# A change to a kernel

A Trainium2 kernel in raw Bass. Each change is traced through the code before it is run; then its result is given, and at the end why.

## The inputs

From the reference program:

~~~python
D_MODEL = 1024
BATCH = 1
SEQ = 256
DEPTH = 2
MEM_LEN = 256
D_FF = 2816
LN_EPS = 1e-5
RMS_EPS = 1e-6
ROPE_THETA = 10000.0
DEEPNORM_ALPHA = (2 * DEPTH) ** 0.25
DEEPNORM_BETA = (8 * DEPTH) ** -0.25
Q_BLOCK = 128
NEG_INF = -1e30
N_BRANCHES = 4
GMLP_CHUNK = 128
GMLP_GROUPS = 4
GMLP_WIDTH = 512
GMLP_GROUP_DIM = GMLP_WIDTH // GMLP_GROUPS
CONV_WIDTH = 512
CONV_K = 3
MLA_HEADS = 8
MLA_Q_RANK = 256
MLA_KV_RANK = 128
MLA_NOPE = 64
MLA_ROPE = 32
MLA_V = 64
NSA_HEADS = 8
NSA_KV_GROUPS = 2
NSA_HPG = NSA_HEADS // NSA_KV_GROUPS
NSA_DIM = 64
NSA_KV_WIDTH = NSA_KV_GROUPS * NSA_DIM
CMP_BLOCK = 32
CMP_STRIDE = 16
SLC_BLOCK = 64
SLC_TOPK = 8
WINDOW = 512
XATTN_HEADS = 4
XATTN_DIM = 128
IN_SPLITS = (GMLP_WIDTH, GMLP_WIDTH,
             CONV_WIDTH, CONV_WIDTH, CONV_WIDTH,
             MLA_Q_RANK, MLA_KV_RANK, MLA_ROPE,
             NSA_HEADS * NSA_DIM) + (NSA_KV_WIDTH,) * 6 + (NSA_HEADS * 3,) + (D_MODEL,) * N_BRANCHES
IN_WIDTH = sum(IN_SPLITS)
def setup_inputs(seed=0):
    out = dict(first_inputs(seed))
    for name, value in second_inputs(seed + 1).items():
        if name != "x":
            out[name + "_2"] = value
    return out
def setup_inputs(seed=0):
    import zlib
    import numpy as np
    out = dict(_drawn_inputs(seed))
    spreads = {}
    factors = {'b_in': 5.232,
     'gmlp_ln_g': 8.0,
     'gmlp_ln_b': 8.0,
     'gmlp_bs': 8.0,
     'mla_qnorm_g': 8.0,
     'mla_kvnorm_g': 8.0,
     'nsa_pe_k': 25.384,
     'nsa_pe_v': 8.0,
     'ple_norm_2': 14.339,
     'gla_gate_bias_2': 3.507,
     'gla_head_norm_2': 3.908,
     'lru_conv_b_2': 3.083,
     'lru_ba_2': 64.0,
     'lru_bx_2': 42.167,
     'hgrn_lb_logits_2': 8.0,
     'hgrn_head_norm_2': 2.842}
    for name, (base, spread) in spreads.items():
        noise = np.random.default_rng([zlib.crc32(name.encode()), seed]).standard_normal(out[name].shape)
        drawn = base * np.exp(spread * noise) if base else spread * noise
        out[name] = __import__('jax').numpy.asarray(drawn.astype(out[name].dtype))
    for name, factor in factors.items():
        out[name] = (out[name] * factor).astype(out[name].dtype)
    return out
~~~

## The kernel

This version passes the check below. Parts that the changes do not touch are left out, as marked.

~~~python
from contextlib import ExitStack
import numpy as np
import concourse.bass as bass
from concourse import mybir
P = 128
F32 = mybir.dt.float32
F32R = mybir.dt.float32r
BF16 = mybir.dt.bfloat16
ACT = mybir.ActivationFunctionType
ALU = mybir.AluOpType
AX = mybir.AxisListType
D = 1024
T = 256
DC = D // P
TT = T // P
FF = 2816
FC = FF // P
DEPTH = 2
ALPHA = float((2 * DEPTH) ** 0.25)
LN_EPS, RMS_EPS = 1e-5, 1e-6
# ... lines 21 to 23 left out
Z_U, Z_V, Z_CB, Z_CC, Z_CH, Z_N = 14, 18, 22, 26, 30, 34
Z_GATES = 4 * DC
# ... lines 26 to 31 left out
def count_blocks():
    ffn = 3 * FC
    first = (2 * ffn + Z_N + 3 + Z_GATES + 4 * 4 + DC
# ... lines 35 to 102 left out
    after = (p[None] > p[:, None]) * NEG
# ... lines 104 to 107 left out
class Tally:
    def __init__(self):
        self.n, self.it, self.per = {}, None, {}
    def value(self, key):
        v = self.n.get(key, 0)
        return v if self.it is None else self.it * self.per[key] + v
    def up(self, key, k=1):
        self.n[key] = self.n.get(key, 0) + k
        return self.value(key)
# ... lines 117 to 126 left out
def build_program(nc, stream, small, table, masks, mix_w, mix_b, wcmp, x_in, mem_in, p_in, out):
# ... lines 128 to 131 left out
    with ctx:
        def sb(name, shape, dt=F32):
            return ctx.enter_context(nc.sbuf_tensor(name, shape, dt))
        def sem(name):
# ... lines 136 to 139 left out
        X = sb("X", [P, DC, T])
        XH = sb("XH", [P, DC, T], F32R)
        XL = sb("XL", [P, DC, T], F32R)
        W8 = sb("W8", [P, DC, T])
        M = sb("M", [P, DC, T])
        Z = sb("Z", [P, Z_N, T])
        G = sb("G", [P, 2, DC, T])
        BH = sb("BH", [P, DC, T], F32R)
        BL = sb("BL", [P, DC, T], F32R)
# ... lines 149 to 159 left out
        S1 = sb("S1", [P, T])
        S2 = sb("S2", [P, 512])
        S3 = sb("S3", [P, 512])
        S4 = sb("S4", [P, 512])
# ... lines 164 to 175 left out
        Y = ctx.enter_context(nc.psum_tensor("Y", [P, 4, 512], F32))
# ... lines 177 to 179 left out
        chunk_ready = sem("chunk_ready")
        bank_taken = [sem(f"bank_taken{i}") for i in range(RING)]
        small_landed, x_landed, wcmp_landed = sem("small_landed"), sem("x_landed"), sem("wcmp_landed")
        mix_landed, in_landed = sem("mix_landed"), sem("in_landed")
        act_step, dve_step = sem("act_step"), sem("dve_step")
        dve_act, dve_pe, act_dve, act_pe = sem("dve_act"), sem("dve_pe"), sem("act_dve"), sem("act_pe")
        scores_ready, pt_ready, o_ready, o_taken, y_ready = (sem("scores_ready"), sem("pt_ready"), sem("o_ready"),
                                                             sem("o_taken"), sem("y_ready"))
        out_stored, pool_const = sem("out_stored"), sem("pool_const")
        def col(name, i=0, k=1):
            a = cols[name][0]
            return SM[:, a + i:a + i + k]
# ... lines 192 to 194 left out
        ONES, IDF = tab("ones"), tab("ident")
# ... lines 196 to 206 left out
        def nsa_unit(u):
# ... lines 208 to 210 left out
            return dict(q=Z[s, Z_Q + c, :], k=Z[s, k, :], v=lambda kt: VSW[:, 2 * br + kt, s], row=64 * g, width=64, c=c,
                        first=False, last=u % 4 == 3, opens=u % 4 == 0, gate=3 * (4 * g + c) + 1 + br, scale=0.125, full=False)
        def cross_unit(h):
            return dict(q=Z[:, 4 + h, :], k=Z[:, h, :], v=lambda kt: Z[:, 8 + 2 * kt:10 + 2 * kt, :].rearrange(
                "p a t -> p (a t)")[:, h * P:h * P + P], row=0, width=P, c=h, first=True, last=True, opens=True, gate=None,
                scale=P ** -0.5, full=True)
        block = ctx.enter_context(nc.Block())
        @block.sync
        def _(sp):
# ... lines 220 to 234 left out
        def _(pool):
            pool.memset(ZB[:, :], 0.0).then_inc(pool_const, 1)
            pool.memset(EPS[:, 0:1], LN_EPS).then_inc(pool_const, 1)
            pool.memset(EPS[:, 1:2], RMS_EPS).then_inc(pool_const, 1)
            pool.memset(EPS[:, 2:3], 1.0).then_inc(pool_const, 1)
            def low(j):
                r, s = j % RAW, j % SPLIT
                pool.tensor_tensor(wl[:, s, :], raw[:, r, :], wh[:, s, :].bitcast(F32), ALU.subtract).then_inc(lo_done, 1)
# ... lines 243 to 251 left out
        def _(pe):
            t = Tally()
            t.n.update(block=0, chunk=0)
            def claim():
                m = t.n["chunk"]
                t.up("chunk")
                b = m % RING
                if m >= RING:
                    pe.wait_ge(bank_taken[b], t.value(("round", b)))
                t.up(("round", b))
                return R[:, b, :]
# ... lines 263 to 266 left out
            def three(o, w, hi, lo, start, stop, begins=False, end=None):
# ... lines 268 to 272 left out
                if end is not None:
                    i.then_inc(end, 1)
            def dense(hi, lo, k_tiles=DC, ready=None):
                s = weights()
                for j in range(8 // k_tiles):
                    o = claim()
                    for k in range(k_tiles):
                        if ready is not None and j == 0:
                            ready(k)
                        a = (j * k_tiles + k) * P
                        three(o[:, 0:T], (slice(None), s, slice(a, a + P)), hi[:, k, :], lo[:, k, :], k == 0,
                              k == k_tiles - 1, begins=j == 0 and k == 0, end=chunk_ready if k == k_tiles - 1 else None)
            def tokens_major(hi, lo, per=2, tiles=DC):
                o = [claim(), claim()]
                for b in range(tiles // per):
                    s = weights()
                    for kk in range(per):
                        k = b * per + kk
                        for tt in range(TT):
                            last = k == tiles - 1
# ... lines 293 to 299 left out
                            if last:
                                i.then_inc(chunk_ready, 1)
            def from_dve(k=1):
                pe.wait_ge(dve_pe, t.up(dve_pe, k))
            def from_act(k=1):
                pe.wait_ge(act_pe, t.up(act_pe, k))
            def taken(m):
# ... lines 307 to 313 stand in the diff
                    dense(XH, XL, ready=ready)
                    dense(XH, XL)
                def down(f, end=None):
                    from_dve()
                    s = weights()
# ... lines 319 to 326 stand in the diff
                        up_pair()
                        down(j)
                    t.leave((FC - 2) // 4)
                up_pair()
                down(FC - 2)
                down(FC - 1, end=y_ready)
            def stats(n, wait):
                o = claim()
                for c in range(n[0]):
                    wait(c)
                    i = pe.matmul(o[:, 0:T], ONES, n[1](c), start=c == 0, stop=c == n[0] - 1, skip_group_check=True)
                i.then_inc(chunk_ready, 1)
            def norm(n, src, mean, wait=None):
# ... lines 340 to 345 stand in the diff
                    for tt in range(TT):
                        i = pe.matmul(S[:, tt * T:tt * T + T], a["q"][:, tt * P:tt * P + P], a["k"], start=True, stop=True,
                                      skip_group_check=True)
# ... lines 349 to 387 left out
            def mixer(l):
# ... lines 389 to 396 left out
                last = t.n["chunk"] - 1
                taken(last)
                for c in (Z_KS, Z_KW, Z_Q, Z_Q + 1, Z_Q + 2, Z_Q + 3):
                    pe.matmul(claim()[:, 0:T], tab("perm64"), Z[:, c, :], start=True, stop=True).then_inc(chunk_ready, 1)
# ... lines 401 to 403 left out
                i.then_inc(chunk_ready, 1)
# ... lines 405 to 409 left out
                i.then_inc(chunk_ready, 1)
# ... lines 411 to 421 left out
                for g in range(2):
# ... lines 423 to 425 left out
                    i.then_inc(chunk_ready, 1)
                from_dve()
                pe.matmul(claim()[:, 0:CMP], tab("perm64"), KC[:, 0, :], start=True, stop=True).then_inc(chunk_ready, 1)
                from_dve()
                pe.matmul(claim()[:, 0:P], tab("sel16", CMP), VCs[:, :], start=True, stop=True).then_inc(chunk_ready, 1)
                from_dve()
                for tt in range(TT):
                    for g in range(2):
# ... lines 434 to 439 left out
                        i.then_inc(chunk_ready, 1)
# ... lines 441 to 444 left out
                i.then_inc(chunk_ready, 1)
# ... lines 446 to 454 left out
                for tt in range(TT):
# ... lines 456 to 459 left out
                    pe.matmul(o, h, wl[sl], start=False, stop=True).then_inc(chunk_ready, 1)
                from_dve()
                pe.matmul(claim()[:, 0:T], tab("place", 64), S1[0:64, :], start=True, stop=True).then_inc(chunk_ready, 1)
                norm(4, lambda c: Z[:, Z_V + c, :], True, lambda c: None)
                from_dve(4)
                for tt in range(TT):
# ... lines 466 to 468 left out
                    i.then_inc(chunk_ready, 1)
                from_act(2)
                VT = W8[:, 4:8, :].rearrange("p (a b) t -> p a (b t)", a=2)
                for g in range(4):
                    o = claim()
                    a = g * P
                    for tt in range(TT):
                        c = slice(tt * P, tt * P + P)
                        pe.matmul(o[:, c], ONES[0:1, :], BSR[:, a:a + P], start=True, stop=False, skip_group_check=True)
                        i = pe.matmul(o[:, c], VT[:, tt, g * P:g * P + P], WS[:, g, :], start=False, stop=True,
                                      skip_group_check=True)
                    i.then_inc(chunk_ready, 1)
# ... lines 481 to 487 left out
                for u in range(0, 16, 4):
                    units[u]["before"] = lambda c=u // 4: pe.matmul(
                        Y[:, 3, 0:T], VCB[:, c, :], S4[:, 0:T], start=True, stop=False, skip_group_check=True)
                attention(units, lambda u: dense(XH, XL))
                for b in range(2):
# ... lines 493 to 516 stand in the diff
                    dense(XH, XL, ready=split_ready if j == 0 else None)
                taken(t.n["chunk"] - 1)
                gu = cols["gate_up"][0]
                for j in range(2):
                    pe.matmul(claim()[:, 0:T], SM[0:16, gu + j * P:gu + j * P + P], Z[0:16, c["lr"], :], start=True,
                              stop=True).then_inc(chunk_ready, 1)
# ... lines 523 to 528 left out
                i.then_inc(chunk_ready, 1)
# ... lines 530 to 532 left out
                for n in range(4):
# ... lines 534 to 538 left out
                    i.then_inc(chunk_ready, 1)
                from_dve()
                ST = Z[:, 30:34, :].rearrange("p n (c v) -> p n c v", c=2)
                for h in range(4):
# ... lines 543 to 546 left out
                    i.then_inc(chunk_ready, 1)
                for j in range(2):
                    o = claim()
                    from_act()
                    pe.matmul(o, ONES, W8[:, 2 * j:2 * j + 2, :].rearrange("p a t -> p (a t)"), start=True,
                              stop=True).then_inc(chunk_ready, 1)
                from_dve()
                s = weights()
                for j in range(8):
# ... lines 556 to 565 stand in the diff
                for _ in range(2):
                    tokens_major(XH, XL)
                KT = G[:, 0, :, :].rearrange("p (t c) k -> p t (c k)", t=2)
                V = G[:, 1, :, :].rearrange("p (t c) k -> p t (c k)", t=2)
                for tt in range(TT):
                    for b in range(2):
# ... lines 572 to 576 left out
                        i.then_inc(chunk_ready, 1)
                from_act()
                for n in range(4):
                    s = slice(64 * (n % 2), 64 * (n % 2) + 64)
                    for b in range(2):
                        o = claim()
                        for h in range(4):
                            k = slice((4 * b + h) * P, (4 * b + h) * P + P)
                            i = pe.matmul(o[:, h * P:h * P + P], KT[s, n // 2, k], V[s, n // 2, k], start=True, stop=True,
                                          skip_group_check=True)
                        i.then_inc(chunk_ready, 1)
# ... lines 588 to 592 left out
                    i.then_inc(y_ready, 1)
                for j in range(4):
                    o = claim()
                    from_act()
# ... lines 597 to 637 stand in the diff
            t = Tally()
            t.n.update(hi=0, chunk=0, begun=1)
            def split_next():
                n = t.n["hi"]
                if t.it is None and n >= NB:
                    return
                act.wait_ge(raw_landed[n % RAW], t.up(("raw", n % RAW), 16))
                if n >= SPLIT:
                    act.wait_ge(block_begun, t.up("begun"))
                t.up("hi")
                act.activation(wh[:, n % SPLIT, :], raw[:, n % RAW, :], ACT.Copy).then_inc(hi_done, 1)
            def step(i):
                i.then_inc(act_step, 1)
                act.wait_ge(act_step, t.up(act_step))
            def give_dve(i):
                i.then_inc(act_dve, 1)
                act.wait_ge(act_dve, t.up(act_dve))
            def give_pe(i):
                i.then_inc(act_pe, 1)
                act.wait_ge(act_pe, t.up(act_pe))
            def from_dve(k=1):
                act.wait_ge(dve_act, t.up(dve_act, k))
            def chunk():
                m = t.n["chunk"]
                act.wait_ge(chunk_ready, t.up("chunk"))
                t.up(("round", m % RING))
                return m, R[:, m % RING, :]
            def skip(k):
                for _ in range(k):
                    m = t.n["chunk"]
                    t.up("chunk")
                    t.up(("round", m % RING))
            def take(i, m, wait=True):
                i.then_inc(bank_taken[m % RING], 1)
                if wait:
                    act.wait_ge(bank_taken[m % RING], t.value(("round", m % RING)))
            def ffn():
                def hidden(j):
                    m, o = chunk()
                    give_dve(act.activation(EB[:, j % 2, :], o[:, 0:T], ACT.Tanh, scale=0.5))
                    skip(1)
                def pair(j):
                    split_next()
                    hidden(j)
                    split_next()
                pair(0)
                per = {"hi": BODY, "chunk": 8, "begun": BODY, act_dve: 4, **{("round", b): 2 for b in range(RING)},
                       **{("raw", r): 32 for r in range(RAW)}}
                with act.Fori(0, (FC - 2) // 4) as it:
                    t.enter(it, per)
                    for j in range(4):
                        pair(j + 1)
                        split_next()
                    t.leave((FC - 2) // 4)
                pair(FC - 1)
                split_next()
                split_next()
            def rstd(n, scale, eps, width=T):
                m, o = chunk()
                step(act.activation(S2[:, 0:width], o[:, 0:width], ACT.Ln, scale=scale, bias=EPS[:, eps:eps + 1]))
                give_dve(act.activation(S3[:, 0:width], S2[:, 0:width], ACT.Exp, scale=-0.5))
            def norm(n, src, mean, scale, eps, bias, hi):
                if mean:
                    skip(1)
                for c in range(n):
                    from_dve()
                    give_pe(act.activation(W8[:, c, :], src(c), ACT.Square))
                rstd(n, scale, eps)
                if hi is not None:
                    for c in range(n):
# ... lines 708 to 713 stand in the diff
                cuts = (0, 256, 512) if a["full"] else (0, 128, 384)
                for tt in range(TT):
                    i = act.activation(PR[:, b, cuts[tt]:cuts[tt + 1]], S[:, cuts[tt]:cuts[tt + 1]], ACT.Exp, scale=a["scale"],
                                       bias=nm[:, b, tt:tt + 1], accum_out=ls[:, b, tt:tt + 1])
# ... lines 718 to 729 left out
            def plain(dst, scale=1.0, wait=False):
                m, o = chunk()
                take(act.activation(dst, o[:, 0:T], ACT.Copy, scale=scale), m, wait)
            def mixer(l):
                def z(c):
                    split_next()
                    m, o = chunk()
                    take(act.activation(Z[:, c, :], o[:, 0:T], ACT.Identity, bias=col(f"b_in{l}", c)), m, wait=False)
# ... lines 738 to 770 left out
                for tt in range(TT):
                    m, o = chunk()
                    take(act.activation(VT[:, tt, :], o, ACT.Copy), m)
                    act.sem_inc(act_pe, 1)
                    t.up(act_pe)
                skip(4)
                def gate(b, c):
# ... lines 778 to 780 left out
                    take(act.activation(G[:, b % 2, c, :], o[:, 0:T], ACT.Tanh, scale=0.5, bias=NB_IN[:, j:j + 1]), m, wait=False)
# ... lines 782 to 786 left out
                attention([nsa_unit(u) for u in range(16)], lambda u: gate(2 + u // 8, u % 8))
                for _ in range(8):
                    split_next()
# ... lines 790 to 807 stand in the diff
                    take(act.activation(Z[:, 8 + 2 * tt:10 + 2 * tt, :].rearrange("p a t -> p (a t)"), o, ACT.Copy), m, wait=False)
                for c in range(4):
                    split_next()
                    m, o = chunk()
                    i = act.activation(Z[:, 4 + c, :], o[:, 0:T], ACT.Copy)
                    take(i, m)
# ... lines 814 to 822 stand in the diff
            def gla():
                c = mixer0_chunks()
                for j in range(c["n"]):
# ... lines 826 to 840 left out
                act.sem_inc(act_pe, 1)
# ... lines 842 to 860 left out
                act.sem_inc(act_dve, 1)
# ... lines 862 to 867 left out
                give_dve(act.activation(W8[:, 0:4, :], W8[:, 0:4, :], ACT.Exp, scale=0.5))
                from_dve()
                give_dve(act.activation(W8[:, 0:4, :], W8[:, 0:4, :], ACT.Tanh, scale=0.7978845608028654))
# ... lines 871 to 879 stand in the diff
                    plain(Z[:, j, :], 1.0 if 8 <= j < 16 else 0.5, wait=j == 23)
                act.sem_inc(act_dve, 1)
                t.up(act_dve)
# ... lines 883 to 900 left out
                act.sem_inc(act_pe, 1)
                t.up(act_pe)
                skip(8)
                act.wait_ge(y_ready, t.up(y_ready, 0) + 4)
# ... lines 905 to 908 left out
                for j in range(4):
                    rstd(1, 1.0 / 128, 1, 512)
                    from_dve()
# ... lines 912 to 920 stand in the diff
            give_pe(act.activation(CMSK[:, :, :].rearrange("p a b -> p (a b)"), Z[:, 1, P:T], ACT.Copy))
            act.wait_ge(pool_const, 4)
            for _ in range(SPLIT - 1):
                split_next()
            from_dve()
# ... lines 926 to 981 stand in the diff
            t.n.update(chunk=0)
            def step(i):
                i.then_inc(dve_step, 1)
                dve.wait_ge(dve_step, t.up(dve_step))
            def give_act(i):
                i.then_inc(dve_act, 1)
                dve.wait_ge(dve_act, t.up(dve_act))
            def give_pe(i):
                i.then_inc(dve_pe, 1)
                dve.wait_ge(dve_pe, t.up(dve_pe))
            def from_act(k=1):
                dve.wait_ge(act_dve, t.up(act_dve, k))
            def chunk():
                m = t.n["chunk"]
                dve.wait_ge(chunk_ready, t.up("chunk"))
                t.up(("round", m % RING))
                return m, R[:, m % RING, :]
            def skip(k):
                for _ in range(k):
                    m = t.n["chunk"]
                    t.up("chunk")
                    t.up(("round", m % RING))
            def take(i, m):
                i.then_inc(bank_taken[m % RING], 1)
                dve.wait_ge(bank_taken[m % RING], t.value(("round", m % RING)))
            def taken():
                m = t.n["chunk"] - 1
                dve.wait_ge(bank_taken[m % RING], t.value(("round", m % RING)))
            tt_, ts_, stt = dve.tensor_tensor, dve.tensor_scalar, dve.scalar_tensor_tensor
            def ffn(scale):
                def hidden(j):
                    b = j % 2
                    e, h = EB[:, b, :], HID[:, b, :]
                    from_act()
                    m, o = chunk()
                    take(stt(e, e, 1.0, o[:, 0:T], ALU.add, ALU.mult), m)
                    m, o = chunk()
                    take(stt(h, e, 0.5 * scale, o[:, 0:T], ALU.mult, ALU.mult), m)
                    step(dve.tensor_copy(HH[:, b, :], h))
                    give_pe(tt_(HL[:, b, :], h, HH[:, b, :].bitcast(F32), ALU.subtract))
                hidden(0)
                with dve.Fori(0, (FC - 2) // 4) as it:
                    t.enter(it, {"chunk": 8, dve_step: 4, dve_pe: 4, act_dve: 4, **{("round", b): 2 for b in range(RING)}})
                    for j in range(4):
                        hidden(j + 1)
                    t.leave((FC - 2) // 4)
# ... lines 1028 to 1053 stand in the diff
                    take(ts_(S1[:, :], o[:, 0:T], scale, None, ALU.mult), m)
                    for c in range(n):
                        give_act(tt_(src(c), src(c), S1[:, :], ALU.subtract))
                elif squares:
                    for c in range(n):
                        dve.sem_inc(dve_act, 1)
# ... lines 1060 to 1109 left out
            def mixer(l):
# ... lines 1111 to 1151 left out
                for tt in range(TT):
# ... lines 1153 to 1159 left out
                    dve.sem_inc(dve_act, 1)
# ... lines 1161 to 1168 left out
                dve.sem_inc(dve_pe, 1)
# ... lines 1170 to 1201 left out
                dve.sem_inc(dve_pe, 1)
                t.up(dve_pe)
                attention([mla_unit(h) for h in range(8)], lambda u: skip(2))
                dve.sem_inc(dve_pe, 1)
# ... lines 1206 to 1219 left out
                dve.sem_inc(dve_act, 1)
# ... lines 1221 to 1224 left out
                dve.sem_inc(dve_pe, 1)
                t.up(dve_pe)
                split(BH[:, 4:8, :], BL[:, 4:8, :], O[:, :, :])
                taken()
                merge(2)
                merge(3)
# ... lines 1231 to 1243 stand in the diff
                give_act(stt(e, x, -1.0, x, ALU.mult, ALU.max))
                step(ts_(x, x, 0.0, None, ALU.min))
                from_act()
                step(tt_(x, x, e, ALU.subtract))
            def gla():
# ... lines 1249 to 1273 left out
                dve.sem_inc(dve_pe, 1)
# ... lines 1275 to 1294 left out
                dve.sem_inc(dve_act, 1)
# ... lines 1296 to 1320 left out
                from_act()
                step(stt(w, w, 1.0, xg, ALU.add, ALU.mult))
                give_act(stt(Z[:, 18:22, :], Z[:, 26:30, :], 0.5, w, ALU.mult, ALU.mult))
# ... lines 1324 to 1330 stand in the diff
                skip(4)
                from_act()
                q, f = Z[:, 0:8, :], Z[:, 8:16, :]
# ... lines 1334 to 1349 left out
                for n in range(4):
# ... lines 1351 to 1362 left out
                    dve.sem_inc(dve_pe, 1)
# ... lines 1364 to 1369 left out
                from_act()
                g, o8 = Z[:, 16:24, :], Z[:, 24:32, :]
                step(stt(g, W8[:, :, :], 1.0, g, ALU.add, ALU.mult))
# ... lines 1373 to 1379 stand in the diff
            step(tt_(LB[:, 2, :], l0, l1, ALU.max))
            step(tt_(LB[:, 0, :], l1, LB[:, 2, :], ALU.subtract))
            give_act(tt_(LB[:, 1, :], l0, LB[:, 2, :], ALU.subtract))
# ... lines 1383 to 1385 left out
            step(tt_(LB[:, 0, :], LB[:, 0, :], LB[:, 2, :], ALU.mult))
            step(stt(LB[:, 1, :], LB[:, 1, :], 0.5, LB[:, 2, :], ALU.mult, ALU.mult))
            step(tt_(LB[:, 0, :], LB[:, 0, :], LB[:, 1, :], ALU.add))
# ... lines 1389 to 1440 stand in the diff
    run = lambda a, n: list(range(a, a + n))
    idx = []
    for a in (kc, vc, ks, vs, kw, vw):
# ... lines 1444 to 1570 left out
~~~

## The check

Each version is built for the chip and then run in the instruction-level simulator with its race detector on. The run must end, and the outputs must be finite and agree with the reference within bounds. A version can fail by a data race, a semaphore race, a deadlock, NaN or inf, wrong values, a read of memory that it has not written, or a refusal by the build. The simulator fills memory that was never written with NaN and refuses most reads of bytes that still belong to an earlier tile.

## Change 1, to the kernel above

~~~diff
--- before.py
+++ after.py
@@ -307,7 +307,7 @@
                 pe.wait_ge(bank_taken[m % RING], m // RING + 1)
             def split_ready(k):
                 from_dve()
-            def ffn(ready):
+            def ffn(ready, early=None):
                 for b in range(4):
                     pe.matmul(Y[:, b, :], ZB[:, 0:P], ZB[:, :], start=True, stop=False, skip_group_check=True)
                 def up_pair(ready=None):
@@ -319,8 +319,10 @@
                     for c in range(DC):
                         three(Y[:, c // 2, (c % 2) * T:(c % 2) * T + T], (slice(None), s, slice(c * P, c * P + P)),
                               HH[:, f % 2, :], HL[:, f % 2, :], False, False, begins=c == 0,
-                              end=end if c == DC - 1 else None)
+                              end=end if c % 2 == 1 else None)
                 up_pair(ready)
+                if early is not None:
+                    early()
                 with pe.Fori(0, (FC - 2) // 4) as it:
                     t.enter(it, {"block": BODY, "chunk": 8, dve_pe: 4, **{("round", b): 2 for b in range(RING)}})
                     for j in range(4):
@@ -340,6 +342,15 @@
                 if mean:
                     stats((n, src), wait)
                 stats((n, lambda c: W8[:, c, :]), lambda c: from_act())
+            def residual_norm(mean):
+                o = [(claim(), X)] if mean else []
+                o.append((claim(), W8))
+                for c in range(DC):
+                    from_act()
+                    for bank, src in o:
+                        i = pe.matmul(bank[:, 0:T], ONES, src[:, c, :], start=c == 0, stop=c == DC - 1, skip_group_check=True)
+                        if c == DC - 1:
+                            i.then_inc(chunk_ready, 1)
             def scores(u, a):
                 S = Y[:, u % 2, :]
                 if a["full"]:
@@ -493,24 +504,23 @@
                     from_dve()
                     for _ in range(4):
                         dense(BH[:, 4 * b:4 * b + 4, :], BL[:, 4 * b:4 * b + 4, :], k_tiles=4)
-                first = t.n["chunk"]
                 for c in range(DC):
                     dense(XH, XL, ready=split_ready if c == 0 else None)
-                return first
             def cross():
-                from_dve(DC + 1)
-                for _ in range(4):
+                from_dve()
+                for _ in range(2):
+                    dense(BH, BL)
+                residual_norm(True)
+                for _ in range(2):
                     dense(BH, BL)
                 tokens_major(BH, BL)
                 for c in range(4):
-                    dense(XH, XL)
+                    dense(XH, XL, ready=split_ready if c == 0 else None)
                 from_act()
                 attention([cross_unit(h) for h in range(4)], lambda u: None)
                 from_dve()
-                first = t.n["chunk"]
                 for _ in range(4):
                     dense(BH, BL, k_tiles=4)
-                return first
             def gla():
                 c = mixer0_chunks()
                 for j in range(c["n"]):
@@ -556,10 +566,8 @@
                     three(claim()[:, 0:T], (slice(None), s, slice(j * P, j * P + P)), BH[:, j % 4, :], BL[:, j % 4, :], True, True,
                           begins=j == 0, end=chunk_ready)
                 from_dve()
-                first = t.n["chunk"]
                 for _ in range(DC):
                     dense(BH, BL)
-                return first
             def hgrn():
                 for j in range(24):
                     dense(XH, XL, ready=split_ready if j == 0 else None)
@@ -597,41 +605,35 @@
                     pe.matmul(o, ONES, W8[:, 2 * j:2 * j + 2, :].rearrange("p a t -> p (a t)"), start=True,
                               stop=True).then_inc(chunk_ready, 1)
                 from_dve()
-                first = t.n["chunk"]
                 for _ in range(DC):
                     dense(BH, BL)
-                return first
             pe.wait_ge(small_landed, 48)
             pe.wait_ge(pool_const, 4)
             from_act()
-            xs = lambda c: X[:, c, :]
             first_split = lambda k: from_dve() if k == 0 else None
             ffn(first_split)
             for l in range(DEPTH):
-                norm(DC, xs, True, lambda c: from_dve())
-                first = mixer(l)
-                norm(DC, xs, True, lambda c, f=first: taken(f + c))
-                first = cross()
-                norm(DC, xs, True, lambda c, f=first: taken(f + c))
+                residual_norm(True)
+                mixer(l)
+                cross()
+                residual_norm(True)
                 ffn(split_ready)
-                norm(DC, xs, True, lambda c: from_dve())
+                residual_norm(True)
                 if l + 1 < DEPTH:
                     ffn(split_ready)
-            from_dve(DC)
             for l in range(DEPTH):
-                norm(DC, None, False)
+                residual_norm(False)
                 ffn(split_ready)
-                norm(DC, None, False)
+                residual_norm(False)
                 gla() if l == 0 else hgrn()
-                norm(DC, None, False)
-                ffn(split_ready)
-                norm(DC, None, False)
-                from_dve(DC + 1)
+                residual_norm(False)
+                ffn(split_ready, early=from_dve)
                 for _ in range(2):
-                    dense(BH, BL, k_tiles=2)
+                    dense(BH[:, 4:6, :], BL[:, 4:6, :], k_tiles=2)
+                residual_norm(False)
                 for c in range(DC):
-                    dense(XH, XL)
-            norm(DC, None, False)
+                    dense(XH, XL, ready=split_ready if c == 0 else None)
+            residual_norm(False)
             assert t.n["block"] == NB, (t.n["block"], NB)
         @block.scalar
         def _(act):
@@ -708,6 +710,27 @@
                         from_dve()
                         b = 0.0 if bias is None else bias(c)
                         give_dve(act.activation(hi[:, c, :], W8[:, c, :], ACT.Identity, bias=b))
+            def square(c):
+                from_dve()
+                act.activation(W8[:, c, :], X[:, c, :], ACT.Square).then_inc(act_pe, 1)
+                t.up(act_pe)
+            def residual_norm(mean, bias=None, hi=XH, beside=None):
+                skip(2 if mean else 1)
+                from_dve()
+                step(act.activation(S3[:, 0:T], S2[:, 0:T], ACT.Ln))
+                give_dve(act.activation(S3[:, 0:T], S3[:, 0:T], ACT.Exp, scale=-0.5))
+                if hi is None:
+                    return
+                for c in range(DC):
+                    from_dve()
+                    b = 0.0 if bias is None else bias(c)
+                    act.activation(hi[:, c, :], W8[:, c, :], ACT.Identity, bias=b).then_inc(act_dve, 1)
+                    t.up(act_dve)
+                    if beside is not None:
+                        beside(c)
+            def squares():
+                for c in range(DC):
+                    square(c)
             def softmax(u, a):
                 from_dve()
                 S, b = Y[:, u % 2, :], u % 2
@@ -790,18 +813,26 @@
                 skip(16)
                 for c in range(DC):
                     from_dve()
+                    if c == 0:
+                        act.dma_start(G[:, 0, :, :], mem_in).then_inc(in_landed, 16)
                     give_dve(act.activation(XH[:, c, :], M[:, c, :], ACT.Copy, scale=0.5))
-                act.dma_start(G[:, 0, :, :], mem_in).then_inc(in_landed, 16)
-                for _ in range(DC):
-                    split_next()
-                skip(DC)
-            def cross():
+                split_next()
+                split_next()
                 from_dve()
                 give_dve(act.activation(BH[:, :, :], G[:, 0, :, :], ACT.Copy))
-                for c in range(4):
+                for c in range(DC):
+                    if c >= 2:
+                        split_next()
+                    skip(1)
+                    square(c)
+            def cross(bias):
+                for c in range(2):
                     split_next()
                     plain(Z[:, c, :])
-                for _ in range(4):
+                residual_norm(True, bias, beside=lambda c: split_next() if c in (1, 3, 5) else None)
+                for c in range(2, 4):
+                    plain(Z[:, c, :])
+                for _ in range(3):
                     split_next()
                 for tt in range(TT):
                     m, o = chunk()
@@ -814,9 +845,11 @@
                 act.sem_inc(act_pe, 1)
                 t.up(act_pe)
                 attention([cross_unit(h) for h in range(4)], lambda u: None)
-                for _ in range(4):
+                for k in range(4):
                     split_next()
-                skip(DC)
+                    skip(2)
+                    square(2 * k)
+                    square(2 * k + 1)
             def logsig_parts(e, n):
                 step(act.activation(e, e, ACT.Exp, scale=-1.0))
                 give_dve(act.activation(e, e, ACT.Ln, bias=EPS[:, 2:3]))
@@ -871,9 +904,10 @@
                 from_dve()
                 step(act.activation(BH[:, 0:4, :], O[:, :, :], ACT.Copy))
                 give_dve(act.activation(BH[:, 4:8, :], Z[:, 18:22, :], ACT.Copy))
-                for _ in range(DC):
+                for c in range(DC):
                     split_next()
-                skip(DC)
+                    skip(1)
+                    square(c)
             def hgrn():
                 for j in range(24):
                     split_next()
@@ -912,9 +946,10 @@
                 give_dve(act.activation(W8[:, :, :], Z[:, 16:24, :], ACT.Tanh))
                 from_dve()
                 give_dve(act.activation(BH[:, :, :], Z[:, 24:32, :], ACT.Copy))
-                for _ in range(DC):
+                for c in range(DC):
                     split_next()
-                skip(DC)
+                    skip(1)
+                    square(c)
             act.wait_ge(small_landed, 48)
             step(act.activation(CAUS[:, :], Z[:, 0:2, :].rearrange("p a t -> p (a t)")[:, 0:3 * P], ACT.Copy))
             step(act.activation(IDB[:, :], IDF, ACT.Copy))
@@ -926,56 +961,54 @@
             give_dve(act.activation(LB[:, 0:2, :], LB[:, 0:2, :], ACT.Exp))
             act.wait_ge(x_landed, 16)
             give_dve(act.activation(XH[:, :, :], X[:, :, :], ACT.Copy))
-            xs = lambda c: X[:, c, :]
             ffn()
-            t.up(y_ready)
             for l in range(DEPTH):
-                ln = lambda i: norm(DC, xs, True, 1.0 / D, 0, lambda c: col(f"ln{i}_b{l}", c), XH)
-                ln(1)
+                bias = lambda i: lambda c: col(f"ln{i}_b{l}", c)
+                squares()
+                residual_norm(True, bias(1))
                 act.dma_start(WC[:, :, :], wcmp[l]).then_inc(wcmp_landed, 16)
                 act.dma_start(WS[:, :, :], mix_w[l]).then_inc(mix_landed, 16)
                 act.dma_start(BSR, mix_b[l]).then_inc(mix_landed, 16)
                 mixer(l)
-                ln(2)
-                cross()
-                ln(3)
+                cross(bias(2))
+                residual_norm(True, bias(3))
                 ffn()
-                t.up(y_ready)
-                if l + 1 < DEPTH:
-                    ln(4)
-                else:
-                    norm(DC, xs, True, 1.0 / D, 0, None, None)
+                squares()
+                residual_norm(True, bias(4), XH if l + 1 < DEPTH else None)
                 if l + 1 < DEPTH:
                     ffn()
-                    t.up(y_ready)
+            squares()
             for l in range(DEPTH):
-                rms = lambda: norm(DC, xs, False, 1.0 / D, 1, None, XH)
-                rms()
+                residual_norm(False)
                 ffn()
-                t.up(y_ready)
-                rms()
+                squares()
+                residual_norm(False)
                 gla() if l == 0 else hgrn()
-                rms()
                 act.dma_start(G[:, 0, 0:2, :], p_in[l]).then_inc(in_landed, 16)
+                residual_norm(False)
+                from_dve()
+                give_dve(act.activation(BH[:, 4:6, :], G[:, 0, 0:2, :], ACT.Copy))
                 ffn()
-                t.up(y_ready)
-                rms()
-                from_dve()
-                give_dve(act.activation(BH[:, 0:2, :], G[:, 0, 0:2, :], ACT.Copy))
-                for j in range(2):
-                    split_next()
-                    for i in range(4):
-                        plain(M[:, 4 * j + i, :], wait=True)
+                split_next()
+                for i in range(4):
+                    plain(M[:, i, :], wait=True)
+                squares()
+                split_next()
+                for i in range(4, 8):
+                    plain(M[:, i, :], wait=True)
+                residual_norm(False)
                 for c in range(DC):
                     split_next()
                     m, o = chunk()
                     take(act.activation(W8[:, c, :], o[:, 0:T], ACT.Tanh, scale=0.5), m)
                     act.sem_inc(act_dve, 1)
                     t.up(act_dve)
-            norm(DC, xs, False, 1.0 / D, 1, None, None)
-            from_dve()
-            act.dma_start(out, X[:, :, :]).then_inc(out_stored, 16)
-            act.wait_ge(out_stored, 16)
+                squares()
+            residual_norm(False, hi=None)
+            for c in range(0, DC, 2):
+                from_dve(2)
+                act.dma_start(out[:, c:c + 2, :], X[:, c:c + 2, :]).then_inc(out_stored, 16)
+            act.wait_ge(out_stored, 16 * (DC // 2))
         @block.vector
         def _(dve):
             t = Tally()
@@ -1028,26 +1061,72 @@
                 hidden(FC - 1)
             def ybank(c):
                 return Y[:, c // 2, (c % 2) * T:(c % 2) * T + T]
-            def add_y(alpha, give):
-                dve.wait_ge(y_ready, t.up(y_ready))
+            def tell(sem, i):
+                i.then_inc(sem, 1)
+                t.up(sem)
+            def add_y(alpha):
                 for c in range(DC):
-                    give(stt(X[:, c, :], X[:, c, :], alpha, ybank(c), ALU.mult, ALU.add))
-            def add_chunks(alpha, signal_act=False):
+                    if c % 2 == 0:
+                        dve.wait_ge(y_ready, t.up(y_ready))
+                    tell(dve_act, stt(X[:, c, :], X[:, c, :], alpha, ybank(c), ALU.mult, ALU.add))
+            def add_chunks(alpha):
                 for c in range(DC):
                     m, o = chunk()
                     take(stt(X[:, c, :], X[:, c, :], alpha, o[:, 0:T], ALU.mult, ALU.add), m)
-                    if signal_act:
-                        dve.sem_inc(dve_act, 1)
-                        t.up(dve_act)
+                    dve.sem_inc(dve_act, 1)
+                    t.up(dve_act)
+            def residual_norm(mean, gain, bias=None, last=False):
+                v, w, y = S2[:, 0:T], S4[:, T:T + T], S3[:, 0:T]
+                if mean:
+                    m, o = chunk()
+                    take(ts_(S1[:, :], o[:, 0:T], 1.0 / D, None, ALU.mult), m)
+                    step(tt_(w, S1[:, :], S1[:, :], ALU.mult))
+                    m, o = chunk()
+                    take(stt(v, o[:, 0:T], 1.0 / D, w, ALU.mult, ALU.subtract), m)
+                    give_act(ts_(v, v, 0.0, LN_EPS, ALU.max, ALU.add))
+                    for c in range(DC):
+                        i = tt_(X[:, c, :], X[:, c, :], S1[:, :], ALU.subtract)
+                        step(i) if c == DC - 1 else tell(dve_step, i)
+                    from_act()
+                else:
+                    m, o = chunk()
+                    take(ts_(v, o[:, 0:T], 1.0 / D, RMS_EPS, ALU.mult, ALU.add), m)
+                    dve.sem_inc(dve_act, 1)
+                    t.up(dve_act)
+                    from_act()
+                step(tt_(w, y, y, ALU.mult))
+                step(stt(w, w, -0.5, v, ALU.mult, ALU.mult))
+                step(stt(y, w, 1.5, y, ALU.add, ALU.mult))
+                if last:
+                    for c in range(DC):
+                        if not mean:
+                            tell(dve_act, stt(X[:, c, :], X[:, c, :], gain(c), y, ALU.mult, ALU.mult))
+                            continue
+                        step(stt(W8[:, c, :], X[:, c, :], gain(c), y, ALU.mult, ALU.mult))
+                        tell(dve_act, ts_(X[:, c, :], W8[:, c, :], bias(c), None, ALU.add))
+                    return
+                ahead = 2
+                for c in range(DC + ahead):
+                    if c < DC:
+                        tell(dve_act, stt(W8[:, c, :], X[:, c, :], gain(c), y, ALU.mult, ALU.mult))
+                    if c >= ahead:
+                        k = c - ahead
+                        from_act()
+                        tell(dve_pe, stt(XL[:, k, :], W8[:, k, :], bias(k) if mean else 0.0, XH[:, k, :].bitcast(F32), ALU.add,
+                                         ALU.subtract))
+                if mean:
+                    for c in range(DC):
+                        i = ts_(X[:, c, :], W8[:, c, :], bias(c), None, ALU.add)
+                        step(i) if c == DC - 1 else tell(dve_step, i)
+                dve.wait_ge(dve_pe, t.value(dve_pe))
             def sharpen(scale, eps, width=T):
                 from_act()
                 m, o = chunk()
                 y, v, w = S3[:, 0:width], S2[:, 0:width], S4[:, 0:width] if width > T else S4[:, T:T + width]
                 take(ts_(v, o[:, 0:width], scale, eps, ALU.mult, ALU.add), m)
                 step(tt_(w, y, y, ALU.mult))
-                step(tt_(w, w, v, ALU.mult))
-                step(ts_(w, w, -0.5, 1.5, ALU.mult, ALU.add))
-                step(tt_(y, y, w, ALU.mult))
+                step(stt(w, w, -0.5, v, ALU.mult, ALU.mult))
+                step(stt(y, w, 1.5, y, ALU.add, ALU.mult))
             def norm(n, src, mean, scale, eps, gain, bias, hi, lo, squares=False, dst=None):
                 if mean:
                     m, o = chunk()
@@ -1231,13 +1310,16 @@
                 for c in range(DC):
                     from_act()
                     give_pe(stt(XL[:, c, :], M[:, c, :], 0.5, XH[:, c, :].bitcast(F32), ALU.mult, ALU.subtract))
-            def cross():
                 dve.wait_ge(in_landed, t.up(in_landed, 16))
                 dve.sem_inc(dve_act, 1)
                 t.up(dve_act)
                 from_act()
                 give_pe(tt_(BL[:, :, :], G[:, 0, :, :], BH[:, :, :].bitcast(F32), ALU.subtract))
-                skip(10)
+                add_chunks(ALPHA)
+            def cross(gain, bias):
+                skip(2)
+                residual_norm(True, gain, bias)
+                skip(8)
                 attention([cross_unit(h) for h in range(4)], lambda u: None)
                 split(BH[:, 0:4, :], BL[:, 0:4, :], O[:, :, :])
             def logsig(x, e, big):
@@ -1324,7 +1406,7 @@
                 from_act()
                 step(tt_(BL[:, 0:4, :], O[:, :, :], BH[:, 0:4, :].bitcast(F32), ALU.subtract))
                 give_pe(tt_(BL[:, 4:8, :], Z[:, 18:22, :], BH[:, 4:8, :].bitcast(F32), ALU.subtract))
-                add_chunks(1.0, signal_act=True)
+                add_chunks(1.0)
             def hgrn():
                 skip(24)
                 from_act()
@@ -1373,7 +1455,7 @@
                 give_act(tt_(o8, o8, g, ALU.mult))
                 from_act()
                 give_pe(tt_(BL[:, :, :], o8, BH[:, :, :].bitcast(F32), ALU.subtract))
-                add_chunks(1.0, signal_act=True)
+                add_chunks(1.0)
             dve.wait_ge(x_landed, 16)
             dve.wait_ge(small_landed, 48)
             l0, l1 = col("lb0", 0, DC), col("lb1", 0, DC)
@@ -1389,52 +1471,44 @@
             step(ts_(LB[:, 2, :], LB[:, 1, :], -1.0, None, ALU.mult))
             from_act()
             give_pe(tt_(XL[:, :, :], X[:, :, :], XH[:, :, :].bitcast(F32), ALU.subtract))
-            xs = lambda c: X[:, c, :]
             ffn(0.5)
             for l in range(DEPTH):
-                ln = lambda i: norm(DC, xs, True, 1.0 / D, LN_EPS, lambda c: col(f"ln{i}_g{l}", c),
-                                    lambda c: col(f"ln{i}_b{l}", c), XH, XL)
-                add_y(ALPHA, give_pe)
-                ln(1)
+                gain = lambda i: lambda c: col(f"ln{i}_g{l}", c)
+                bias = lambda i: lambda c: col(f"ln{i}_b{l}", c)
+                add_y(ALPHA)
+                residual_norm(True, gain(1), bias(1))
                 mixer(l)
+                cross(gain(2), bias(2))
                 add_chunks(ALPHA)
-                ln(2)
-                cross()
-                add_chunks(ALPHA)
-                ln(3)
+                residual_norm(True, gain(3), bias(3))
                 ffn(0.5)
-                add_y(ALPHA, give_pe)
-                if l + 1 < DEPTH:
-                    ln(4)
-                else:
-                    norm(DC, xs, True, 1.0 / D, LN_EPS, lambda c: col(f"ln4_g{l}", c), lambda c: col(f"ln4_b{l}", c), None, None)
+                add_y(ALPHA)
+                residual_norm(True, gain(4), bias(4), last=l + 1 == DEPTH)
                 if l + 1 < DEPTH:
                     ffn(0.5)
             for l in range(DEPTH):
-                def rms(gain, squares=False):
-                    norm(DC, xs, False, 1.0 / D, RMS_EPS, lambda c: col(gain, c), None, XH, XL, squares=squares)
-                rms(f"ffn_g{l}_0", squares=l == 0)
+                rms = lambda name: residual_norm(False, lambda c: col(name, c))
+                rms(f"ffn_g{l}_0")
                 ffn(0.5)
-                add_y(1.0, give_act)
+                add_y(1.0)
                 rms(f"mix_g{l}")
                 gla() if l == 0 else hgrn()
                 rms(f"ffn_g{l}_1")
-                ffn(0.5)
-                add_y(1.0, give_act)
-                rms(f"ple_g{l}")
                 dve.wait_ge(in_landed, t.up(in_landed, 16))
                 dve.sem_inc(dve_act, 1)
                 t.up(dve_act)
                 from_act()
-                give_pe(tt_(BL[:, 0:2, :], G[:, 0, 0:2, :], BH[:, 0:2, :].bitcast(F32), ALU.subtract))
+                give_pe(tt_(BL[:, 4:6, :], G[:, 0, 0:2, :], BH[:, 4:6, :].bitcast(F32), ALU.subtract))
+                ffn(0.5)
+                add_y(1.0)
                 skip(8)
+                rms(f"ple_g{l}")
                 for c in range(DC):
                     skip(1)
                     from_act()
                     step(stt(M[:, c, :], W8[:, c, :], 1.0, M[:, c, :], ALU.add, ALU.mult))
                     give_act(stt(X[:, c, :], M[:, c, :], 0.5, X[:, c, :], ALU.mult, ALU.add))
-            norm(DC, xs, False, 1.0 / D, RMS_EPS, lambda c: col("final_g", c), None, None, None)
-            dve.sem_inc(dve_act, 1)
+            residual_norm(False, lambda c: col("final_g", c), last=True)
 def in_columns():
     at = np.cumsum([0, 512, 512, 512, 512, 512, 256, 128, 32, 512] + [128] * 6 + [24] + [D] * 4)
     u, v, cb, cc, ch, ql, kvl, kr, q, kc, vc, ks, vs, kw, vw, gt, ga = at[:17]
~~~

### Trace

1. The hunks, in order.
   - PE `ffn`: takes `early`; `down` signals `y_ready` on odd `c`, one increment per Y bank.
   - PE `residual_norm`: claims one or two ring banks and consumes `act_pe` per column.
   - PE `mixer`, `cross`, `gla`, `hgrn` and the main flow: lose `first`; `cross` and the main flow use the new norm. The PLE input moves to `BH/BL[:, 4:6]`.
   - ACT: new `square`, `residual_norm`, `squares`. `mem_in` is loaded earlier into `G[:, 0]`. The calls `t.up(y_ready)` after each `ffn()` are deleted. The output is stored in four DMAs.
   - DVE: `add_y` waits `y_ready` per bank; `add_chunks` always signals; a new `residual_norm` uses S1, S2, S3, S4[:, T:2T], W8, XL; `sharpen` is algebraically refolded; the call order changes.

2. `down` with `end=y_ready`. Columns 0..7 map to banks `c // 2`, so ends fall at c = 1, 3, 5, 7, four increments per FFN where there was one. DVE `add_y` does `if c % 2 == 0: dve.wait_ge(y_ready, t.up(y_ready))`. In the first FFN the waits are 1, 2, 3, 4. Does DVE read bank 0 while PE writes it? PE has moved to bank 1 when bank 0 is signalled, and the Trainium skill's PSUM page says matmuls complete in program order and that different banks do not collide. This closes.

3. ACT and DVE norm with mean. DVE signals 8 columns of X; ACT `square` waits each, writes W8[c] and raises `act_pe`; PE `from_act()` per c reads X[c] and W8[c]. X[c] is ordered through DVE to ACT to PE. DVE then takes two banks, matching ACT `skip(2)`, and signals `v`. ACT reads S2, writes S3 in two steps and gives `act_dve`; DVE waits after subtracting. W8 is rewritten only after the statistics chunk was received, so PE's reads of W8 are over. This closes.

4. The two-ahead loop. At i = 0 and 1 only W8 columns are told; at i = 2, `from_act()` for column 0 precedes XL[0]; at i = 9, column 7. ACT consumes 8 `dve_act`, DVE 8 `act_dve`, PE 8 `dve_pe` through `split_ready`. The final X write follows all W8 writes, the last of which ACT confirmed. Counts agree.

5. `cross` chunks. Before attention PE claims 2 dense, 2 norm, 2 dense, 2 token-major, 4 dense: 12. Before attention ACT has 2 plains, skip 2, 2 plains, 2 and 4: 12. DVE has skip 2, take 2, skip 8: 12. ACT's split calls before attention are 2 + 3 + 3 = 8, as in the old 4 + 4. No deadlock from counts.

6. `mem_in` into G[:, 0] at c = 0. Can a merge still read that half? Gates alternate with `b % 2`; `merge(2)` belongs to half 0 and comes before `merge(3)`, and the `from_dve()` for column 0 precedes the DMA. The printed order of `merge(2)` then `merge(3)` on DVE closes most of it; the merge bodies are left out.

7. `early=from_dve`. DVE gives 8 XL columns, then BL[4:6], then `hidden(0)`. PE consumes 8 in `up_pair(ready)`, then one in `early()`, then the `down` waits. The order matches. BH[4:6] was last read by the mixer's output dense, whose chunks DVE had taken before ACT's squares.

8. The deleted counts on ACT. The old ACT code ran `t.up(y_ready)` after each `ffn()`. Does any remaining ACT line depend on that tally? ACT `hgrn` has, unaltered: `act.wait_ge(y_ready, t.up(y_ready, 0) + 4)`. `up` with k = 0 returns the current tally.

9. Old values at that line. FFNs before `hgrn`: one at the start; in the first depth loop one for l = 0, one more since l + 1 < DEPTH, and one for l = 1; then in the second loop two for l = 0 and one for l = 1. That is 7. The old ACT tally is 7, so the wait is for 11, and PE had raised 7 plus the four `i.then_inc(y_ready, 1)` of `hgrn`. Exact.

10. New values. PE has raised 7 × 4 = 28 before `hgrn`, and its four increments lead to 32. On ACT every printed `t.up(y_ready)` is gone, so `t.up(y_ready, 0)` gives 0 and the wait is for 4. That was met when the first FFN of the program ended. The wait orders nothing here.

11. Does another wait cover it? Just before it ACT does `act.sem_inc(act_pe, 1)`, `t.up(act_pe)`, `skip(8)`; `skip` only moves tallies. PE starts from that `act_pe` with `from_act()`, and four times forms 2 chunk banks from KT and V and then runs the matmuls whose end is `i.then_inc(y_ready, 1)`. So at the moment ACT passes, PE has the whole state computation and Y output still ahead. Lines 905 to 908, what ACT reads, are left out; a wait for the four `y_ready` signals is needed there only because ACT consumes what these matmuls write, and the statistics over squared W8 follow at once. The printed waits give no other edge from those matmuls to ACT.

12. Could DVE supply the edge? DVE's own tally rises by 4 per FFN, so its waits are consistent, but ACT has no printed `from_dve()` between the `act_pe` increment and this wait. PE and ACT run unsynchronised except by semaphores, and the Trainium skill's PSUM page says TensorE writing with ScalarE reading one bank and quadrant collides without arbitration.

13. Output. DVE tells eight X columns; ACT stores pairs after `from_dve(2)`, waits 64 = 16 × 4. Closes.

14. Ranking. Steps 2 to 7 and 13 close on counts. The fault of steps 8 to 12 lies on every schedule: ACT in `hgrn` is let through by stale `y_ready` counts and would read PE's PSUM results with no order against the writes. Stale values would also be wrong, but the race detector should meet the unordered access first. The semaphore itself only rises and this wait is met by long-finished increments, so a data race is forecast rather than a semaphore race.

Verdict before the run: it fails with a data race (chance of passing: 5 in 100).

### Result

The version failed with a data race.

~~~text
PsumBankConflict: PSUM bank conflict (core 0): PE WRITE(Y) and the earlier Activation READ(Y) both use PSUM bank 0, partitions 0-31, and nothing orders them: the earlier instruction is Activation instruction #1684 and engine PE is only synchronized with Activation instructions through #1682.
Prior Instruction I-17082 : ACT Activation wait:S[act_step]>=99 out=[dt.float32@W8_set:[[2048, 128], [1, 512]]] in=[dt.float32@Y_set:[[2048, 128], [1, 512]], 0, 1, 0] func=ActivationFunctionType.Square  update:S[act_pe]++1
Current Instruction I-12310 :  PE Matmult wait:S[dve_pe]>=376 out=[dt.float32@Y_set:[[2048, 128], [1, 64]]] in=[dt.float32@Z_set:[[8704, 128], [1, 64]], dt.float32@M_set:[[2048, 128], [1, 128]]] start_tensor_calc=True stop_tensor_calc=True tile_size=(128, 128) tile_position=(0, 0) 
~~~

## Trying a fix

Steps 8 to 12 found it: in `hgrn`, ACT waits for `y_ready` 4 instead of 32. The `Square` that reads Y, #1684, therefore precedes the PE matmul waiting on `dve_pe` 376. A repair can count four signals per FFN on ACT; `ffn` covers all seven calls.

~~~diff
--- before.py
+++ after.py
@@ -693,4 +693,5 @@
                     t.leave((FC - 2) // 4)
                 pair(FC - 1)
+                t.up(y_ready, DC // 2)
                 split_next()
                 split_next()
~~~

Seven `ffn` calls before `hgrn` bring the ACT tally to 28, so the wait becomes 32, which PE reaches only with the fourth `y_ready` signal of `hgrn`. The count stands after `t.leave`, outside the loop. It adds no instruction, and PE reaches the higher target, so no new deadlock is expected. The remaining risk is what the first fault hid: the end of `hgrn`, the last layer's norms and the four-part store. Their printed counts and orders close. Chance of passing: 90 in 100.

The patched version passed the check.

The pass confirms that the wait for 32 orders the reads of Y in `hgrn`, and nothing the first fault hid failed; the patched version was not run on a chip. The patch cures the fault and gives up nothing. "`ffn` covers all seven calls" is false: ACT calls `ffn` eight times, seven of them before the wait. Restoring a count after each call, now by 4, would also do.

## Why change 1 failed

The deciding rule comes from the code: a wait on a rising count orders only what that count needs. Before the change, one `t.up(y_ready)` beside each FFN's one increment kept ACT's target in step with PE. A chip could be harmed (not run): ACT could read unfinished Y, and the Trainium skill's PSUM page says overlapping accesses to one bank and quadrant are not arbitrated.

The trace in hindsight. The forecast was right. Steps 8 to 10 decided it, and they recount correctly. The message bears out step 11's inference about the left-out ACT lines: a Square reads Y into W8, and nothing orders a later PE write of Y against it. That this write is one of `hgrn`'s Y matmuls is likely, as those lines are left out. Step 5 is false in "ACT's split calls before attention are 2 + 3 + 3 = 8, as in the old 4 + 4": the `Z[:, 4 + c, :]` loop, also before attention, adds four, so both versions have 12. The balance it claims still holds. Step 6 rested on left-out merge bodies and step 11 on lines 905 to 908 of ACT and 588 to 592 of PE. The patched version's pass supports the closings of steps 2 to 7 and 13 in the simulator.

To carry over. When a change alters how many increments a shared semaphore gets, or deletes an engine's tally updates, recompute every remaining wait on it on every engine. A wait whose target earlier increments already meet orders nothing against the work that signals later.
